# A change to a kernel

A Trainium2 kernel in raw Bass. Each change is traced through the code before it is run; then its result is given, and at the end why.

## The inputs

From the reference program:

~~~python
D_MODEL = 1024
BATCH = 1
SEQ = 256
DEPTH = 2
MIX_WIDTH = D_MODEL
SSD_HEADS = 8
SSD_HEAD_DIM = 64
SSD_INNER = SSD_HEADS * SSD_HEAD_DIM
SSD_GROUPS = 2
SSD_STATE = 128
SSD_CONV = 4
SSD_CHUNK = 256
SSD_XBC = SSD_INNER + 2 * SSD_GROUPS * SSD_STATE
SC_HEADS = 4
SC_HEAD_DIM = 64
SC_WIDTH = SC_HEADS * SC_HEAD_DIM
SC_CONV = 3
NSA_HEADS = 4
NSA_HEAD_DIM = 64
NSA_WIDTH = NSA_HEADS * NSA_HEAD_DIM
NSA_KV = NSA_HEAD_DIM
CMP_BLOCK = 32
CMP_STRIDE = 16
CMP_HIDDEN = 128
SEL_BLOCK = 64
SEL_TOPK = 16
SEL_LOCAL = 2
WINDOW = 512
Q_BLOCK = 128
ROPE_THETA = 10000.0
D_FF = 2752
FFN_CONV = 3
EPS = 1e-6
NEG = -1e30
FORCE = 1e9
IN_SIZES = (SSD_INNER, SSD_XBC, SSD_HEADS, SC_WIDTH, SC_WIDTH, SC_WIDTH, NSA_WIDTH,
            NSA_KV, NSA_KV, NSA_KV, NSA_KV, NSA_KV, NSA_KV, 3 * NSA_HEADS)
N_IN = sum(IN_SIZES)
GRID_W = 64
CTX_LEN = 256
N_MIXERS = 4
N_MOD = 9
D_FF_2 = 2816
ROPE_BASE = 10000.0
ROPE_DIM = 64
NEG_INF = -1e30
MLA_HEADS = 8
MLA_Q_RANK = 512
MLA_NOPE = 128
def setup_inputs(seed=0):
    out = dict(first_inputs(seed))
    for name, value in second_inputs(seed + 1).items():
        if name != "x":
            out[name + "_2"] = value
    return out
def setup_inputs(seed=0):
    import zlib
    import numpy as np
    out = dict(_drawn_inputs(seed))
    spreads = {}
    factors = {'ssd_d': 5.875,
     'ssd_norm_w': 3.509,
     'cmp_k_pos': 8.0,
     'cmp_v_pos': 8.0,
     'ffn_norm_w': 3.17,
     'ffn_conv_b': 3.16,
     'final_norm_w': 2.776,
     'mod_b_2': 2.872,
     'norm_g_2': 8.0,
     'final_norm_g_2': 2.802,
     'mla_q_norm_2': 8.0,
     'mla_kv_norm_2': 8.0,
     'swa_sink_2': 8.0}
    for name, (base, spread) in spreads.items():
        noise = np.random.default_rng([zlib.crc32(name.encode()), seed]).standard_normal(out[name].shape)
        drawn = base * np.exp(spread * noise) if base else spread * noise
        out[name] = jnp.asarray(drawn.astype(out[name].dtype))
    for name, factor in factors.items():
        out[name] = (out[name] * factor).astype(out[name].dtype)
    return out
~~~

## The kernel

This version passes the check below. Parts that the changes do not touch are left out, as marked.

~~~python
from contextlib import ExitStack
import concourse.bass as bass
import numpy as np
from concourse import mybir
F32 = mybir.dt.float32
F32R = mybir.dt.float32r
ALU = mybir.AluOpType
ACT = mybir.ActivationFunctionType
AXX = mybir.AxisListType.X
P = 128
DM = 1024
KD = DM // P
T = 256
# ... lines 14 to 16 left out
HEADS, HDIM, GROUPS, STATE = 8, 64, 2, 128
INNER = HEADS * HDIM
XBC = INNER + 2 * GROUPS * STATE
SC = 256
FF1, FF1_TILES = 2752, 22
CMP_BLOCK, CMP_STRIDE, N_CMP = 32, 16, 15
TM = HEADS + 64 + 64 + 12
U_KCVC, U_VCKC, U_KS, U_KW, U_Q, U_SCB, U_SCC, U_SCH, U_XBC, U_Z, U_TILES = 0, 1, 2, 3, 4, 6, 8, 10, 12, 20, 24
PAD = 3
UW = PAD + T
FF2_TILES = 22
N_MOD = 9
MLA_HEADS, SWA_HEADS, SWA_KV = 8, 16, 4
RAW = 4
HALVES = 2
PANEL = 2048
# ... lines 33 to 38 stand in the diff
CHUNKS = LAYERS * N_MOD * KD
STAGES = []
for _l in range(LAYERS):
    STAGES += [(f"l{_l}_in", 13, PANEL), (f"l{_l}_out", 4, PANEL), (f"l{_l}_up", FF1_TILES, PANEL),
               (f"l{_l}_down", 2 * KD, DOWN)]
def ffn_stages(name):
    return [(name + "_up0", HALF_FF, PANEL), (name + "_down0", KD, DOWN),
            (name + "_up1", HALF_FF, PANEL), (name + "_down1", KD, DOWN)]
STAGES += ffn_stages("m0a") + [("mla_down", 4, PANEL), ("mla_o", 4, PANEL)] + ffn_stages("m0b") + ffn_stages("m1a")
STAGES += [("swa_qkv", 7, PANEL), ("swa_o", 4, PANEL), ("m1b_up", FF2_TILES, PANEL), ("m1b_down", 2 * KD, DOWN)]
WIDTH = {name: width for name, _, width in STAGES}
IN_ORDER = (0, 1, 2, 3, 7, 8, 9, 10, 11, 12, 5, 6, 4)
PAIR_W = 1536
DOWN_ORDER, PAIR_ORDER = (2, 0, 1, 3), (1, 0)
FIRST = {"mla_down": DOWN_ORDER[0:2]}
# ... lines 54 to 64 left out
for _name, _steps in ([("l0_down", [*range(0, 14, 2), 13, 15]), ("l1_in", IN_ORDER[6:9:2]), ("l1_out", range(1, 2)),
                       ("l1_down", range(0, 8, 2))]
                      + [("m0a_up0", range(HALF_FF)), ("m0a_down0", range(4)), ("m0a_up1", range(HALF_FF)),
                         ("m0b_up0", range(HALF_FF)), ("m0b_up1", range(HALF_FF)),
                         ("m1a_up0", range(HALF_FF)), ("m1a_up1", range(7))]):
# ... lines 70 to 87 left out
for _k, (_name, _n, _) in enumerate(ORDER):
# ... lines 89 to 95 left out
    out, at = {}, 0
# ... lines 97 to 100 left out
PARAMS, PARAM_W = table(
    [(f"{n}{l}", w) for l in range(LAYERS) for n, w in (
        ("attn_norm", KD), ("ffn_norm", KD), ("conv_w", 32), ("conv_b", 8), ("dt_bias", HEADS), ("a_log", HEADS),
        ("d_skip", 4), ("ssd_norm", 4), ("sc_w", 6), ("pos", CMP_BLOCK), ("k_w2", P), ("v_w2", 64),
# ... lines 105 to 112 left out
        self.at = {}
    def take(self, name, n):
        base = self.at.get(name, 0)
        self.at[name] = base + n
# ... lines 117 to 142 left out
def two_blocks(nc, xT, ctxT, params_d, consts_d, weights, out_d):
    ctx = ExitStack()
    with ctx:
        bytes_at = [nc.sbuf_base + 31 & ~31]
        def sb(name, shape, dt=F32, at=None):
            off = bytes_at[0] if at is None else at
            size = 4 * int(np.prod(shape[1:])) + 31 & ~31
            if at is None:
                bytes_at[0] += size
            assert off + size <= nc.sbuf_usable_end, name
            return nc.alloc_sbuf_tensor_at("sb_" + name, shape, dt, offset=off)
        sems = {}
        def S(name):
            if name not in sems:
                sems[name] = ctx.enter_context(nc.semaphore(name))
            return sems[name]
        raw = [sb(f"raw{s}", [P, PANEL]) for s in range(RAW)]
        w_hi = [sb(f"w_hi{s}", [P, PANEL], F32R) for s in range(HALVES)]
# ... lines 161 to 183 stand in the diff
        modT = sb("modT", [P, LAYERS * N_MOD * KD, 2])
        cond = sb("cond", [P, 2, DM])
        sq = sb("sq", [P, 2, 2 * T])
        sq_sum = sb("sq_sum", [P, 2 * T])
        eps = sb("eps", [P, 1])
        eps_squared = sb("eps_squared", [P, 1])
        first_gain = sb("first_gain", [P, KD])
        root_warm = sb("root_warm", [P, 1])
        gate_shift = sb("gate_shift", [P, 2])
        rstd = sb("rstd", [P, 2 * T])
        inv = {n: sb(f"inv{n}", [P, P]) for n in (1024, 512, 256)}
        A = bytes_at[0]
        bytes_at[0] += 12288
        sbS = sb("sbS", [P, 2, 512], at=A)
        sbP = sb("sbP", [P, 2, 512], at=A + 4096)
# ... lines 199 to 205 stand in the diff
        sil = sb("sil", [P, 2, 2 * T], at=A)
        prod = sb("prod", [P, 2 * T], at=A + 4096)
        ucv = sb("ucv", [P, 2, 2, 2 + T], at=A + 6144)
        products = sb("products", [P, DM], at=A + 6144)
        raw_end = [sb(f"raw_end_{n}", [P, RAW_W], F32R, at=A + 6144 + 2048 * i) for i, n in enumerate(("hi", "lo"))]
        cond_diag = sb("cond_diag", [P, 2, 512], at=A + 4096)
        cva = sb("cva", [P, 2, 2, T], at=H)
        raw_last = [sb(f"raw_last_{n}", [P, T], F32R, at=H + 4096 + 1024 * i) for i, n in enumerate(("hi", "lo"))]
        swS = sb("swS", [P, 2, 2, 512], at=A)
        swr = sb("swr", [P, 2, 2 * T], at=A)
        nPC = sb("nPC", [P, 2, 2, 16])
        hid_parts = sb("hid_parts", [P, P])
        pick = sb("pick", [P, 2, N_CMP])
        stat = sb("stat", [P, 2, 32])
# ... lines 220 to 223 left out
        hid = sb("hid", [P, 2, N_CMP])
        kc = sb("kc", [P, 2, N_CMP])
        vc = sb("vc", [N_CMP, 64])
# ... lines 227 to 231 left out
            at, w = CONSTS[name]
            return consts[:, at + a:at + (w if b is None else b)]
        def region(at, *shape):
            n = int(np.prod(shape))
            v = mid[:, at:at + n]
            return (v.rearrange("p (a b) -> p a b", a=shape[0]) if len(shape) == 2 else v), at + n
        ident = con("ident")
        U, at = region(0, U_TILES, UW)
        xc, at = region(at, 8, T)
        xdt, at = region(at, 2, INNER)
        yss = U[:, 0:4, PAD:UW]
        nsa_y = U[:, 4:6, PAD:UW]
        krq, at = region(at, 4, T)
        tm, at = region(at, 2, TM)
# ... lines 246 to 252 stand in the diff
            qn, at = region(at, 2, 512)
            qr, at = region(at, 512)
            qrot, at = region(at, T)
            kn, at = region(at, 2, 512)
            vv, at = region(at, 4, T)
            pairs.append((qn, qr, qrot, kn, vv))
# ... lines 259 to 265 stand in the diff
        def latent_low(k):
            return lat_lo[k // 3][:, k % 3, :]
        def pair_bank(p, t):
            return bank[2 + (7 * p + t) % 2]
        def rot_bank(p):
            return pair_bank(p, 6) if p else bank[5]
        def lat_unit(u):
            p, b = u // 4, u % 4
            return p, b, slice(b * P, (b + 1) * P), 512 if b < 2 else T
        def h_of(N):
            return h_wide if N > T else h_thin
        def raw_of(k, shifted=False):
# ... lines 278 to 285 stand in the diff
        def ctx_scaled(k):
            return sil[:, k % 2, k // 2 % 2 * T:k // 2 % 2 * T + T]
        def part_bank(m, s):
            return bank[6] if (m, s) == (KD - 2, 1) else bank[4] if s else bank[4 + m % 2]
        def out_bank(m):
            return bank[(0, 2, 3, 4, 5, 6, 0, 2)[m]]
        def in_bank(j):
            return bank[j % 2 if j < 10 else 0]
        halves = (slice(0, 64), slice(64, P))
        def nsa_unit(u):
            i, b = u // 2, u % 2
            return i, b, slice(b * P, (b + 1) * P), (b + 1) * P
        def swa_unit(u):
            return u // 2, u % 2, slice(u % 2 * P, (u % 2 + 1) * P), halves
        def streams(n):
# ... lines 301 to 303 left out
        def _(sp):
            for half in range(2):
                sp.dma_start(res[:, 4 * half:4 * half + 4, 0:T], xT[:, 4 * half:4 * half + 4, :]).then_inc(S(f"x_in{half}"), 16)
            sp.dma_start(params[:, :], params_d).then_inc(S("params_in"), 16)
            sp.sem_inc(S("raw_free"), RAW)
            for k, (name, n, width) in enumerate(ORDER):
# ... lines 310 to 320 left out
            sp.dma_start(out_d, normed_f[:, :, 0:T]).then_inc(S("stored"), 16)
# ... lines 322 to 339 left out
        def _(pe):
# ... lines 341 to 409 left out
            def first_panels(name, order, ready, sums):
                ws = {}
                for s in order:
                    at = slice(s * T, (s + 1) * T)
                    for n in range(2):
                        if s == order[0]:
                            ws[n] = panel(name, FIRST.get(name, (0, 1))[n])
                        for k in range(KD):
                            if n == 0:
                                ready(s, k)
                            for half in range(2):
                                last = mm3(bank[2 * n + half][:, at], cols(ws[n], (half * KD + k) * P),
                                           both(h_wide, slice(None), k, at), k == 0, k == KD - 1)
# ... lines 423 to 426 left out
            def project_by_stream(name, ready):
                b = take("res_done", KD + 2)
                sums = norm_by_stream()
                h = h_wide
# ... lines 431 to 437 left out
                                pe.wait_ge(S("res_done"), b + KD - 1)
                            elif m >= 2 and s == 0:
                                pe.wait_ge(S("res_done"), b + m - 1)
                            for k in range(KD):
                                if m == s == 0:
                                    ready(k)
                                last = mm3(o[:, at], cols(w, (t * KD + k) * P), both(h, slice(None), k, at),
                                           k == 0, k == KD - 1)
                                if s == 1 and t == 0 and k == 4:
                                    sums(0)
                            if n < KD // 2 - 1:
                                last.then_inc(S("panels_used" if t else "half_panel"), 1)
                            else:
                                last.then_inc(S("panels_used" if s and t else "part_done"), 1)
                return sums
# ... lines 453 to 459 stand in the diff
                for m in range(KD):
                    ws.append(panel(name, m))
                    if m >= 2:
                        pe.wait_ge(S("res_done"), b + m - 1)
                    for k in range(HALF_FF):
                        if m == 0 and k in (0, HALF_FF - 1):
                            pe.wait_ge(S("ff_mid"), mid_base + HALF_FF - (0 if k else 1))
                        last = tile(m, ws[m], k, slice(0, 2 * T if m < KD - 2 else T))
                    last.then_inc(S("panels_used" if m < KD - 2 else "part_done"), 1)
                for m in (KD - 2, KD - 1):
                    if m == KD - 1:
                        pe.wait_ge(S("res_done"), b + KD - 1)
                    for k in range(HALF_FF):
                        last = tile(m, ws[m], k, slice(T, 2 * T), 1)
# ... lines 474 to 477 left out
            def project(name, N, ready):
                b = take("res_done", KD)
                h = h_of(N)
                for n in range(KD // 2):
                    w = panel(name, n)
                    for t in range(2):
                        m = 2 * n + t
                        if m >= 2:
                            pe.wait_ge(S("res_done"), b + m - 1)
                        for k in range(KD):
                            if m == 0:
                                ready(k)
                            last = mm3(bank[4 + t][:, 0:N], cols(w, (t * KD + k) * P), both(h, slice(None), k),
                                       k == 0, k == KD - 1)
# ... lines 492 to 498 stand in the diff
                    m, part = n // per, n % per
                    if part == 0 and m >= 2:
                        pe.wait_ge(S("res_done"), b + m - 1)
                    for k in range(HALF_FF):
                        if n < per and k in (0, HALF_FF - 2, HALF_FF - 1):
                            pe.wait_ge(S("ff_mid"), mid_base + part * HALF_FF + (k + 1 if k else HALF_FF - 2))
                        last = mm3(bank[4 + m % 2][:, 0:N], cols(w, k * P),
                                   both(f, slice(None), part * HALF_FF + k),
                                   part == 0 and k == 0, part == per - 1 and k == HALF_FF - 1)
                    last.then_inc(S("panels_used"), 1)
            def up(name, count, N, sem, ready=None, first=0):
                b = take(sem, count)
                h = h_of(N)
                for n in range(first, count):
# ... lines 513 to 515 left out
                    for half in range(2):
                        o = bank[2 * (n % 2) + half][:, 0:N]
                        for k in range(KD):
                            if ready and n == half == 0:
                                ready(k)
                            last = mm3(o, cols(w, (half * KD + k) * P), both(h, slice(None), k), k == 0, k == KD - 1)
                    last.then_inc(S("panels_used"), 1)
                return b
            def ffn1_raw(l):
# ... lines 525 to 527 left out
                def step(n, w, half, k, start):
                    return mm3(bank[1 - n % 2][:, half * T:(half + 1) * T], cols(w, (half * KD + k) * P),
                               [x[:, 0:T] for x in raw_of(k)], start, k == KD - 1)
                for n in range(FF1_TILES):
# ... lines 532 to 534 left out
                    if n == 0:
                        for half in range(2):
                            for k in range(KD - 1):
                                ready(k)
                                step(n, w, half, k, half == k == 0)
                            if half == 0:
                                norm(KD, T, 1024)
                        ready(KD - 1)
                    for half in range(2):
                        for k in range(KD) if n else (KD - 1,):
                            last = step(n, w, half, k, k == 0)
                    last.then_inc(S("panels_used"), 1)
            def ffn2_raw(name):
                ready = split_input(T)
                b = take("ff_mid", FF2_TILES)
                def step(n, w, half, k):
                    return mm3(bank[2 * (n % 2) + half][:, 0:RAW_W], cols(w, (half * KD + k) * P),
                               [x[:, :] for x in raw_of(k, True)],
                               k == 0, k == KD - 1)
                for n in range(FF2_TILES):
# ... lines 555 to 557 left out
                    if n == 0:
                        pe.wait_ge(S("shift_split"), 1)
                        for half in range(2):
                            for k in range(KD - 1):
                                ready(k)
                                step(n, w, half, k)
                            if half == 0:
                                norm(KD, T, 1024)
                        ready(KD - 1)
                    for half in range(2):
                        for k in range(KD) if n else (KD - 1,):
                            last = step(n, w, half, k)
                    last.then_inc(S("panels_used"), 1)
                down(name + "_down", T, b)
            def ffn2_wide(name, sums, order=(0, 1)):
                first_panels(name + "_up0", order, stream_input(order), sums)
                b = up(name + "_up0", HALF_FF, 2 * T, "ff_mid", first=2)
                down(name + "_down0", 2 * T, b)
                b = up(name + "_up1", HALF_FF, 2 * T, "ff_mid")
                return down_by_stream(name + "_down1", b)
            def mixers(l):
                L = f"l{l}"
                ready = split_input(T)
                h = h_thin
# ... lines 582 to 606 left out
                for i, t in enumerate((U_KCVC, U_KS, U_Q, U_Q + 1)):
# ... lines 608 to 627 left out
                for i in range(CMP_BLOCK // 2):
                    for c in range(2):
                        rows, at = 64 * c + 32 * (i % 2), (16 * c + i) * N_CMP
                        last = mm(bank[6][rows:rows + 32, 0:P], tpos[:, at:at + 32], ws[c][:, i * P:(i + 1) * P], i < 2, i >= 14)
# ... lines 632 to 641 left out
                mm(bank[6][:, P:P + 2 * N_CMP], hid_parts[:, :], pick[:, :, :].rearrange("p c n -> p (c n)"),
# ... lines 643 to 645 left out
                mm(bank[6][:, 160:160 + N_CMP], par(f"k_w2{l}"), hid[:, 0, :], True, True)
                mm(bank[6][0:N_CMP, 192:256], hid[:, 1, :], par(f"v_w2{l}"), True, True).then_inc(S("cmp_kv"), 1)
# ... lines 648 to 663 left out
                for g in range(GROUPS):
# ... lines 665 to 669 left out
                def spread(t):
# ... lines 671 to 674 left out
                    for h2, at in enumerate((0, 32)):
# ... lines 676 to 678 left out
                def head_pair(t):
# ... lines 680 to 682 left out
                    o, p = bank[6 + t % 2], decays[t % 2]
                    for kb, to, at in ((0, slice(0, T), slice(0, T)), (1, slice(P, T), slice(T, 384))):
                        for h2, rows in enumerate(halves):
# ... lines 686 to 688 left out
                def scores(u):
# ... lines 690 to 694 left out
                    for r in range(2):
                        for h2, rows in enumerate(halves):
                            mm(bank[2 + h2][:, r * W:(r + 1) * W], krq[rows, 2 + i, qs], krq[rows, r ^ h2, 0:W], True, True)
                    mm(bank[1][:, 0:2 * N_CMP], krq[:, 2 + i, qs], kc[:, :, :].rearrange("p h n -> p (h n)"), True,
                       True).then_inc(S("nsa_scored"), 1)
                def flips(u):
# ... lines 701 to 709 left out
                    for h2 in range(2):
                        pe.wait_ge(S("nsa_probs"), 2 * (n0 + u) + h2 + 1)
                        nc.tensor.transpose(bank[6 + u % 2][0:N_CMP, (1 + h2) * P:(2 + h2) * P], nPC[:, u % 2, h2, 0:N_CMP], ident)
# ... lines 713 to 716 left out
                def product(u):
# ... lines 718 to 720 left out
                    for h2, rows in enumerate(halves):
                        mm(o[rows, 0:P], vc[:, :], nPCT[0:N_CMP, h2, :], True, False)
                    for c in range(2 * b + 2):
                        branch, kb = divmod(c, b + 1)
                        for h2, rows in enumerate(halves):
# ... lines 726 to 800 left out
            h = h_wide
# ... lines 802 to 870 left out
            def lat_scores(u):
# ... lines 872 to 879 left out
                if b < 2:
                    for h2, rows in enumerate(halves):
                        mm(bank[h2][:, 0:T], qrot[rows, q], key_rope[rows, 0:T], False, False)
                for h2, rows in enumerate(halves):
# ... lines 884 to 926 left out
            def rotate(g):
                if g >= 2:
                    pe.wait_ge(S("swa_rope"), g - 1)
                for t in range(2):
                    turn = mm(bank[6 + g % 2][:, t * T:(t + 1) * T], con("rot"),
                              sq_q[:, 2 * g + t, :] if g < 4 else sq_k[:, 2 * t, 0:T], True, True)
                turn.then_inc(S("swa_rot"), 1)
            def swa_scores(u):
# ... lines 935 to 940 left out
                for a, x in ((0, sq_qrot), (T, sq_q)):
                    for h2, rows in enumerate(heads):
# ... lines 943 to 998 left out
            def swa_products(u):
# ... lines 1000 to 1005 left out
                for c in range(4):
                    for h2, rows in enumerate(heads):
# ... lines 1008 to 1021 left out
        def _(act):
# ... lines 1023 to 1091 left out
            def enter(after, tools, shift, first=True, x_done=None, c_half=None):
                _, part, root = tools
                b = take("norm_scaled", 2 * KD)
                def tile(n):
# ... lines 1096 to 1098 left out
                    run(h_wide[0][:, k, at], normed_f[:, k, at], ACT.Identity, bias=mod(*shift, k, s)).then_inc(S("norm_high"), 1)
# ... lines 1100 to 1121 left out
            def high_input(N, shift=None, K=KD):
# ... lines 1123 to 1125 left out
                for k in range(K):
                    for s, at in streams(N):
                        n += 1
                        act.wait_ge(S("norm_scaled"), b + n)
                        if shift:
                            last = run(h[:, k, at:at + T], normed_f[:, k, at:at + T], ACT.Identity,
                                       bias=mod(*shift, k, s))
                        else:
                            last = run(h[:, k, at:at + T], normed_f[:, k, at:at + T], ACT.Copy)
# ... lines 1135 to 1153 left out
                    ahead()
                    tile(2 * n + 1)
                sweep(name, KD // 2, body, after, defer=True)
                high(after, 1)
                root()
                nc.scalar.preload_act_table(ACT.Silu)
            def project(name, N, after):
                tile = res_square(N)
                def body(n, ahead):
                    ahead()
                    tile(2 * n)
                    tile(2 * n + 1)
                sweep(name, KD // 2, body, after, defer=True)
            def ffn1(l, after):
                name = f"l{l}"
# ... lines 1169 to 1175 stand in the diff
                def ctx_square(k):
                    if k == 0:
                        act.wait_ge(S("ctx_in"), 16)
                    if k > 2:
                        act.wait_ge(S("sq_added"), ctx_adds + k - 2)
                    out = sq_sum if k == 0 else sq[:, k % 2, :]
                    run(out[:, T:2 * T], res[:, k, T:2 * T], ACT.Square).then_inc(S("norm_sq"), 1)
                def gated(n):
                    act.wait_ge(S("gate_ready"), g + n + 1)
                    run(sil[:, n % 2, 0:T], cva[:, n % 2, 0, :], ACT.Silu).then_inc(S("gate_act"), 1)
                def mid_high(n):
                    act.wait_ge(S("product_ready"), p + n + 1)
                    run(fh[:, n, :], prod[:, n % 2 * T:(n % 2 + 1) * T], ACT.Copy).then_inc(S("mid_high"), 1)
                def tile(n, ahead):
                    j = n % 2
# ... lines 1191 to 1194 left out
                    for half in range(2):
                        w, c = (params[:, w0 + 8 * n + 4 * half + i:w0 + 8 * n + 4 * half + i + 1] for i in (2, 3))
                        last = run(cva[:, j, half, :], ucv[:, j, half, 2:2 + T], ACT.Identity, scale=w, bias=c)
# ... lines 1198 to 1210 left out
            def down_to_streams(name, after):
# ... lines 1212 to 1223 left out
                def body(n, ahead):
# ... lines 1225 to 1228 left out
                    if 7 <= n < 7 + KD:
                        k = n - 7
                        act.wait_ge(S("norm_scaled"), sc + k + 1)
                        run(h_wide[0][:, k, T:2 * T], ctx_scaled(k), ACT.Identity,
# ... lines 1233 to 1242 left out
                for k in range(KD):
                    act.wait_ge(S("norm_scaled"), sc + KD + k + 1)
                    run(h_wide[0][:, k, 0:T], normed_f[:, k, 0:T], ACT.Identity,
# ... lines 1246 to 1268 left out
            def ffn2_wide(name, after, shift, **kw):
                up2(name + "_up0", HALF_FF, 2 * T, name + "_down0")
                down(name + "_down0", 2 * T, name + "_up1", last=False)
                up2(name + "_up1", HALF_FF, 2 * T, name + "_down1")
# ... lines 1273 to 1277 left out
            def mixers(l):
# ... lines 1279 to 1323 left out
                run(hid[:, :, :], bank[6][:, P:P + 2 * N_CMP].rearrange("p (c n) -> p c n", c=2),
# ... lines 1325 to 1342 left out
                def ssd_gap(t):
# ... lines 1344 to 1346 left out
                    for h2 in range(2):
                        hh, p, src = 2 * t + h2, decays[t % 2], bank[2 + 2 * (t % 2) + h2]
# ... lines 1349 to 1351 left out
                def ssd_exp(t):
                    act.wait_ge(S("ssd_gap"), d + t + 1)
                    p = decays[t % 2][:, :, :]
                    run(p, p, ACT.Exp, scale=-1.0).then_inc(S("ssd_exp"), 1)
                def exps(u):
# ... lines 1357 to 1362 left out
                    for h2 in range(2):
                        p = nPC[:, q, h2, 0:N_CMP]
                        last = run(p, p, ACT.Exp, bias=s[:, 6 + 3 * h2:7 + 3 * h2], scale=0.125)
                    last.then_inc(S("nsa_exp"), 1)
                def copies(u):
# ... lines 1368 to 1373 left out
                    run(nPCT[0:N_CMP, :, :], bank[6 + u % 2][0:N_CMP, P:3 * P].rearrange("p (h t) -> p h t", h=2),
# ... lines 1375 to 1379 left out
                def nsa_high(i):
                    act.wait_ge(S("nsa_out"), n0 + 2 * i + 2)
                    run(h_thin[0][:, 6 + i, :], nsa_y[:, i, :], ACT.Copy).then_inc(S("mix_high"), 1)
# ... lines 1383 to 1413 left out
                for i in range(2):
                    act.wait_ge(S("sc_ready"), 2 * l + i + 1)
                    run(h_thin[0][:, 4 + i, :], sct[:, i, :], ACT.Copy).then_inc(S("mix_high"), 1)
# ... lines 1417 to 1421 left out
                for k in range(4):
                    act.wait_ge(S("ssd_scaled"), high_y + k + 1)
                    run(h_thin[0][:, k, :], yss[:, k, :], ACT.Copy).then_inc(S("ssd_high"), 1)
# ... lines 1425 to 1507 left out
            def lat_high(u):
                p, _, q, _ = lat_unit(u)
                act.wait_ge(S("lat_prod"), u + 1)
                run(h_wide[0][:, 2 * p:2 * p + 2, q], bank[6 + u % 2][:, 0:T].rearrange("p (h t) -> p h t", h=2),
# ... lines 1512 to 1534 left out
            def swa_panel(n):
                panel_done("swa_qkv", n)
                if n < 4:
                    last = run(sq_q[:, 2 * n:2 * n + 2, :], bank[n % 2][:, :].rearrange("p (a t) -> p a t", a=2), ACT.Copy)
# ... lines 1539 to 1565 left out
            def swa_high(u):
                i, _, q, _ = swa_unit(u)
                act.wait_ge(S("swa_prod"), u + 1)
                run(h_thin[0][:, i, q], bank[6 + u % 2][:, 0:P], ACT.Copy).then_inc(S("swa_high"), 1)
# ... lines 1570 to 1582 left out
        def _(dve):
# ... lines 1584 to 1640 left out
            def low_input(gain, shift=None):
# ... lines 1642 to 1644 left out
                for n in range(KD + 2):
                    if n < KD:
                        V.scalar_tensor_tensor(normed_f[:, n, 0:T], res[:, n, 0:T], gain(n), rstd[:, 0:T], ALU.mult,
                                               ALU.mult).then_inc(S("norm_scaled"), 1)
                    if n >= 2:
                        k = n - 2
                        dve.wait_ge(S("norm_high"), b + k + 1)
                        input_low(normed_f[:, k, 0:T], h_thin, k, slice(0, T), shift and mod(*shift, k, 0))
                return done
            def input_low(f, h, k, at, shift):
                hi, lo = (x[:, k, at] for x in h)
                if shift is None:
                    ins = V.tensor_tensor(lo, f, hi.bitcast(F32), ALU.subtract)
                else:
                    ins = V.scalar_tensor_tensor(lo, f, shift, hi.bitcast(F32), ALU.add, ALU.subtract)
                ins.then_inc(S("norm_split"), 1)
            def enter(after, gate_of, gain, shift, landed, first=True, x_done=None, c_half=None):
# ... lines 1662 to 1672 left out
                def scaled(n):
                    s, k = divmod(n, KD)
                    at = slice(s * T, (s + 1) * T)
                    V.scalar_tensor_tensor(normed_f[:, k, at], res[:, k, at], gain(k, s), rstd[:, at], ALU.mult,
                                           ALU.mult).then_inc(S("norm_scaled"), 1)
                def split_low(n):
# ... lines 1679 to 1681 left out
                    input_low(normed_f[:, k, at], h_wide, k, at, mod(*shift, k, s))
# ... lines 1683 to 1716 left out
            def normed(K, N, src, dst, gain, sem):
# ... lines 1718 to 1721 left out
            def split(hi, lo, src):
                link(V.tensor_copy(hi, src))
                return V.tensor_tensor(lo, src, hi.bitcast(F32), ALU.subtract)
# ... lines 1725 to 1744 left out
            def down(name, N, after, gate_of=None, last=True):
                per = 2 * T // N
                def body(n, ahead):
                    if n % per == per - 1:
                        panel_done(name, n)
                        add_tile(n // per, N, gate_of)
                    ahead()
                sweep(name, KD * per, body, after, defer=last)
            def ffn1(l, after):
                name = f"l{l}"
                link(V.memset(ucv[:, :, :, 0:2], 0.0))
                cb = take("conv_begun", FF1_TILES)
                ga = take("gate_act", FF1_TILES)
                mh = take("mid_high", FF1_TILES)
# ... lines 1759 to 1765 stand in the diff
                                    ALU.mult).then_inc(S("product_ready"), 1)
                def mid_low(n):
                    dve.wait_ge(S("mid_high"), mh + n + 1)
                    V.tensor_tensor(fl[:, n, :], prod[:, n % 2 * T:(n % 2 + 1) * T], fh[:, n, :].bitcast(F32),
                                    ALU.subtract).then_inc(S("ff_mid"), 1)
                def tile(n, ahead):
                    j = n % 2
                    panel_done(name + "_up", n)
                    r = rstd[:, 0:T].unsqueeze(1).to_broadcast([P, 2, T])
                    V.tensor_tensor(ucv[:, j, :, 2:2 + T], bank[1 - j][:, :].rearrange("p (a t) -> p a t", a=2), r,
                                    ALU.mult).then_inc(S("up_evac"), 1)
                    if n >= 2:
                        mid_low(n - 2)
                    ahead()
# ... lines 1780 to 1782 left out
                    for tap in (1, 0):
                        for half in (1, 0):
                            c = cva[:, j, half, :]
                            w = params[:, w0 + 8 * n + 4 * half + tap:w0 + 8 * n + 4 * half + tap + 1]
                            ins = V.scalar_tensor_tensor(c, ucv[:, j, half, tap:tap + T], w, c, ALU.mult, ALU.add)
                            ins.then_inc(S("dve_tap" if tap or half else "gate_ready"), 1)
# ... lines 1789 to 1800 left out
            def down_to_streams(name, after):
# ... lines 1802 to 1805 left out
                def split_low(n):
                    k, at = n % KD, slice(T, 2 * T) if n < KD else slice(0, T)
                    dve.wait_ge(S("norm_high"), b + n + 1)
                    input_low(ctx_scaled(k) if n < KD else normed_f[:, k, at], h_wide, k, at, mod(0, 0, k, 1 if n < KD else 0))
# ... lines 1810 to 1831 left out
                low(after, 1)
                dve.wait_ge(S("rms_done"), c + 2)
                link(V.reciprocal(rstd[:, 0:T], rstd[:, 0:T]))
                for n in range(KD + 2):
                    if n < KD:
                        V.scalar_tensor_tensor(normed_f[:, n, 0:T], res[:, n, 0:T], first_gain[:, n:n + 1], rstd[:, 0:T],
                                               ALU.mult, ALU.mult).then_inc(S("norm_scaled"), 1)
                    if n >= 2:
                        split_low(KD + n - 2)
                dve.wait_ge(S("rms_done"), c + 3)
                link(V.reciprocal(rstd[:, T:2 * T], rstd[:, T:2 * T]))
                for k in range(KD):
                    V.scalar_tensor_tensor(res[:, k, 0:T], res[:, k, 0:T], par("final1", k, k + 1), rstd[:, T:2 * T],
                                           ALU.mult, ALU.mult).then_inc(S("final1"), 1)
                dve.wait_ge(S("final1"), KD)
# ... lines 1847 to 1853 stand in the diff
                        dve.wait_ge(S("ff_mid"), mb + n)
                    v, g = bank[2 * (n % 2) + 1][:, 0:N], sil[:, n % 2, 0:N]
                    V.tensor_tensor(prod[:, 0:N], g, v, ALU.mult)
                    link(V.tensor_tensor(fh[:, n, :], g, v, ALU.mult))
                    V.tensor_tensor(fl[:, n, :], prod[:, 0:N], fh[:, n, :].bitcast(F32),
                                    ALU.subtract).then_inc(S("ff_mid"), 1)
                    ahead()
                sweep(name, count, tile, after)
            def shift_columns(l, c):
                q = (l * N_MOD + c) * KD
                hi, lo = (x[:, :, T:RAW_W] for x in raw_in)
                link(V.tensor_copy(hi, modT[:, q:q + KD - 1, :]))
                V.tensor_tensor(lo, modT[:, q:q + KD - 1, :], hi.bitcast(F32), ALU.subtract)
                hi, lo = (x[:, T:RAW_W] for x in raw_end)
                link(V.tensor_copy(hi, modT[:, q + KD - 1, :]))
                V.tensor_tensor(lo, modT[:, q + KD - 1, :], hi.bitcast(F32), ALU.subtract).then_inc(S("shift_split"), 1)
            def project_raw(name, after, gain, gate_of=None, at=None):
# ... lines 1871 to 1873 left out
                def raw_low(k):
                    dve.wait_ge(S("norm_high"), b + k + 1)
                    hi, lo = (x[:, 0:T] for x in raw_of(k, gate_of))
                    V.scalar_tensor_tensor(lo, res[:, k, 0:T], gain(k), hi.bitcast(F32), ALU.mult,
# ... lines 1878 to 1881 left out
                    if n:
                        raw_low(2 * n - 1)
                    if n == KD // 2 - 1:
                        raw_low(2 * n)
                    panel_done(name, n)
                    add_tile(2 * n + 1, T, gate_of, at)
                    if n < KD // 2 - 1:
                        raw_low(2 * n)
                    if (name, 1) in IN_TWO_GOES and 1 <= n <= 2:
                        mod_part(name, 1, n - 1)
                    ahead()
                sweep(name, KD // 2, body, after, defer=True)
                raw_low(KD - 1)
                low(after, 1)
                rms(KD, T)
# ... lines 1897 to 1903 stand in the diff
                    if n:
                        dve.wait_ge(S("ff_mid"), mb + n)
                    gate_bank, value_bank = bank[2 * (n % 2)], bank[2 * (n % 2) + 1]
                    V.tensor_copy(gate_shift[:, n % 2:n % 2 + 1], gate_bank[:, T:T + 1])
                    V.tensor_tensor(sil[:, n % 2, T:2 * T], gate_bank[:, 0:T], rstd[:, 0:T],
                                    ALU.mult).then_inc(S("gate_scaled"), 1)
                    link(V.tensor_tensor(v, value_bank[:, 0:T], rstd[:, 0:T], ALU.mult))
                    if n == 0:
                        ahead()
                    dve.wait_ge(S("gate_act"), ga + n + 1)
                    g, shift = sil[:, n % 2, 0:T], value_bank[:, T:T + 1]
                    V.scalar_tensor_tensor(prod[:, 0:T], v, shift, g, ALU.add, ALU.mult)
                    link(V.scalar_tensor_tensor(fh[:, n, :], v, shift, g, ALU.add, ALU.mult))
                    V.tensor_tensor(fl[:, n, :], prod[:, 0:T], fh[:, n, :].bitcast(F32),
                                    ALU.subtract).then_inc(S("ff_mid"), 1)
# ... lines 1919 to 1923 left out
            def ffn2_wide(name, l, c, after, shift, **kw):
                up2(name + "_up0", HALF_FF, 2 * T, name + "_down0")
                mod_half(l, c)
                down(name + "_down0", 2 * T, name + "_up1", (l, c), last=False)
                up2(name + "_up1", HALF_FF, 2 * T, name + "_down1")
# ... lines 1929 to 1948 left out
            def mixers(l):
# ... lines 1950 to 1953 left out
                V.memset(tpos[:, CMP_BLOCK * N_CMP:], 0.0)
# ... lines 1955 to 1987 left out
                def turned(x, bank_at):
# ... lines 1989 to 1991 left out
                    rs = ropet[:, 0, :].rearrange("p (a t) -> p a t", a=2)
                    xs = ropet[:, 1, :].rearrange("p (a t) -> p a t", a=2)
# ... lines 1994 to 1999 left out
                def keys():
# ... lines 2001 to 2003 left out
                    if l == 0:
                        parts = ident.rearrange("p (c j n) -> p c j n", c=2, j=2)
                        V.memset(kc[:, :, :], 0.0)
                        V.tensor_tensor(pick[:, :, :], parts[:, :, 0, 0:N_CMP], parts[:, :, 1, 0:N_CMP], ALU.add)
                    low_rows, high_rows = halves
                    V.tensor_tensor(kvr[low_rows, :], rs[low_rows, 0, :], xs[low_rows, 0, :], ALU.add)
                    V.tensor_tensor(kvr[high_rows, 0:T - 1], rs[low_rows, 0, 1:T], xs[low_rows, 0, 1:T], ALU.add)
                    V.tensor_copy(kvv[low_rows, :], U[high_rows, U_KCVC, PAD:UW])
                    V.tensor_copy(kvv[high_rows, 0:T - 1], U[high_rows, U_KCVC, PAD + 1:UW])
# ... lines 2013 to 2015 left out
                    for c, kv in enumerate((kvr, kvv)):
                        tok = kv[:, :].rearrange("p (n j) -> p j n", j=CMP_STRIDE)
                        for half in range(2):
                            i = slice(8 * half, 8 * half + 8)
                            ps = par(f"pos{l}", 16 * c, 16 * c + 16)[:, i].unsqueeze(2).to_broadcast([P, 8, N_CMP])
                            ins = V.tensor_tensor(tpos_of[:, c, i, :], tok[:, 0:CMP_STRIDE:2, half:half + N_CMP], ps,
# ... lines 2022 to 2031 left out
                def short_conv(t):
                    cc = U[:, U_SCC + t, :]
                    w = par(f"sc_w{l}", 3 * t, 3 * t + 3)
                    o = sct[:, t, :]
# ... lines 2036 to 2040 left out
                def short_gate(t):
                    dve.wait_ge(S("in_evac"), e + 13)
                    V.tensor_tensor(sct[:, t, :], sct[:, t, :], U[:, U_SCB + t, PAD:UW], ALU.mult).then_inc(S("sc_ready"), 1)
# ... lines 2044 to 2074 left out
                for h2, rows in enumerate(halves):
                    V.tensor_copy(kc[rows, h2, :], bank[6][rows, 160:160 + N_CMP])
                V.tensor_copy(vc[:, :], bank[6][0:N_CMP, 192:256]).then_inc(S("kv_ready"), 1)
# ... lines 2078 to 2091 left out
                def maxes(u):
# ... lines 2093 to 2099 left out
                    for h2 in range(2):
                        ins = V.tensor_tensor_reduce(nPC[:, q, h2, 0:N_CMP], bank[1][:, N_CMP * h2:N_CMP * h2 + N_CMP],
                                                     cadd[:, b, 0:N_CMP], 1.0, -3e38, ALU.add, ALU.max, s[:, 3 * h2:3 * h2 + 1])
                    link(ins)
                    V.tensor_scalar(s[:, 6:12], s[:, 0:6], -0.125, None, ALU.mult).then_inc(S("nsa_max"), 1)
                def probs(u):
# ... lines 2106 to 2108 left out
                    for h2 in range(2):
                        p = nPC[:, q, h2, 0:N_CMP]
                        ins = V.tensor_tensor_reduce(p, p, keep[:, b, 0:N_CMP], 1.0, 0.0, ALU.mult, ALU.add,
# ... lines 2112 to 2117 left out
                    for h2 in range(2):
                        p = nPC[:, q, h2, 0:N_CMP]
# ... lines 2120 to 2124 left out
                def decay_scores(g):
                    dve.wait_ge(S("cb_ready"), 2 * l + g + 1)
                    V.tensor_tensor(cbT[:, g, 0:T], bank[6 + g][:, 0:T], tri[:, 0, :], ALU.mult)
                    link(V.tensor_tensor(cbT[:, g, T:384], bank[6 + g][:, T:384], tri[:, 1, P:T], ALU.mult))
                def mats(t):
                    dve.wait_ge(S("ssd_exp"), d + t + 1)
                    p = decays[t % 2][:, :, :]
                    c = cbT[:, t // 2, :].unsqueeze(1).to_broadcast([P, 2, 384])
# ... lines 2133 to 2138 left out
                def mixed_low(n):
                    src, k = (sct[:, n, :], 4 + n) if n < 2 else (nsa_y[:, n - 2, :], 4 + n)
                    dve.wait_ge(S("mix_high"), 4 * l + n + 1)
                    V.tensor_tensor(h_thin[1][:, k, :], src, h_thin[0][:, k, :].bitcast(F32),
# ... lines 2143 to 2187 left out
                for k in range(4):
                    dve.wait_ge(S("ssd_high"), y2 + k + 1)
                    V.tensor_tensor(h_thin[1][:, k, :], yss[:, k, :], h_thin[0][:, k, :].bitcast(F32),
# ... lines 2191 to 2200 left out
            for half in range(2):
                dve.wait_ge(S(f"x_in{half}"), 16)
# ... lines 2203 to 2207 left out
            normed(2, 2 * T, lambda k: lat[:, 4 + k, :], lambda k: lat[:, 4 + k, :],
# ... lines 2209 to 2212 left out
            def latent_split(k, hi, n, sem):
                dve.wait_ge(S(hi), n + 1)
# ... lines 2215 to 2250 left out
            def lat_low(u):
                p, _, q, _ = lat_unit(u)
                dve.wait_ge(S("lat_high"), u + 1)
                V.tensor_tensor(h_wide[1][:, 2 * p:2 * p + 2, q], bank[6 + u % 2][:, 0:T].rearrange("p (h t) -> p h t", h=2),
                                h_wide[0][:, 2 * p:2 * p + 2, q].bitcast(F32), ALU.subtract).then_inc(S("lat_low"), 1)
# ... lines 2256 to 2290 left out
            def swa_rope(g):
                dve.wait_ge(S("swa_rot"), g + 1)
                rot = bank[6 + g % 2][:, :].rearrange("p (a t) -> p a t", a=2)
                rope(sq_qrot[:, 2 * g:2 * g + 2, :], sq_q[:, 2 * g:2 * g + 2, :], rot, con("cos2"), con("sin2"), 2,
# ... lines 2295 to 2337 left out
            def swa_low(u):
                i, _, q, _ = swa_unit(u)
                dve.wait_ge(S("swa_high"), u + 1)
                V.tensor_tensor(h_thin[1][:, i, q], bank[6 + u % 2][:, 0:P], h_thin[0][:, i, q].bitcast(F32),
# ... lines 2342 to 2358 left out
            normed(KD, T, lambda k: res[:, k, 0:T], lambda k: normed_f[:, k, 0:T], lambda k: par("final2", k, k + 1),
                   "final_out")
def tiles_of(w):
    K, M = w.shape
    k, m = -(-K // P), -(-M // P)
    full = np.zeros((k * P, m * P), np.float32)
    full[:K, :M] = w
# ... lines 2366 to 2379 left out
def constants():
    c = np.zeros((P, CONST_W), np.float32)
    def put(name, v):
        at, w = CONSTS[name]
# ... lines 2384 to 2391 left out
    half = 32
    inv1 = f32(1.0) / (f32(10000.0) ** (np.arange(half, dtype=f32) / f32(half)))
# ... lines 2394 to 2405 left out
    end = np.arange(16) * CMP_STRIDE + CMP_BLOCK - 1
# ... lines 2407 to 2411 left out
def kernel(**inputs):
# ... lines 2413 to 2417 left out
        at, w = PARAMS[name]
# ... lines 2419 to 2426 left out
    for l in range(LAYERS):
# ... lines 2428 to 2434 left out
        w[f"l{l}_cmp"] = np.stack([a[n][l].reshape(CMP_BLOCK // 2, 2, 64, P).transpose(1, 2, 0, 3).reshape(P, PANEL)
# ... lines 2436 to 2449 left out
        put(f"pos{l}", np.concatenate([a[n][l].reshape(CMP_BLOCK // 2, 2, 64).transpose(1, 2, 0).reshape(P, -1)
# ... lines 2451 to 2456 left out
        for j, s in enumerate("ab"):
# ... lines 2458 to 2463 left out
            else:
                for part in range(2):
                    w[f"m{l}{s}_up{part}"] = gv[part * HALF_FF:(part + 1) * HALF_FF]
# ... lines 2467 to 2510 left out
~~~

## The check

Each version is built for the chip and then run in the instruction-level simulator with its race detector on. The run must end, and the outputs must be finite and agree with the reference within bounds. A version can fail by a data race, a semaphore race, a deadlock, NaN or inf, wrong values, a read of memory that it has not written, or a refusal by the build. The simulator fills memory that was never written with NaN and refuses most reads of bytes that still belong to an earlier tile.

## Change 1, to the kernel above

~~~diff
--- before.py
+++ after.py
@@ -33,6 +33,9 @@
 HALF_FF = 11
 DOWN = HALF_FF * P
 RAW_W = T + 2
+ROW_H, ROW_HX = 2 * T + 2, T + 2
+ROW_F, ROW_FX = 2 * T + 4, T + 2
+H_PART, HX_PART, F_PART = (4 * n + 31 & ~31 for n in (KD * ROW_H, KD * ROW_HX, HALF_FF * ROW_F))
 MODW = 1
 MOD_PANELS = LAYERS * N_MOD * DM // MODW
 MOD_FIRST, MOD_COUNT = {"mod": 0}, {"mod": MOD_PANELS}
@@ -161,23 +164,25 @@
         w_lo = [sb(f"w_lo{s}", [P, PANEL], F32R) for s in range(HALVES)]
         res = sb("res", [P, KD, 2 * T])
         H = bytes_at[0]
-        bytes_at[0] += 32768
-        h_wide = [sb(f"h_{n}", [P, KD, 2 * T], F32R, at=H + 16384 * i) for i, n in enumerate(("hi", "lo"))]
-        h_thin = [sb(f"hx_{n}", [P, KD, T], F32R, at=H + 8192 * i) for i, n in enumerate(("hi", "lo"))]
-        raw_in = [sb(f"raw_{n}", [P, KD - 1, RAW_W], F32R, at=H + 16384 + 7232 * i) for i, n in enumerate(("hi", "lo"))]
-        ropet = sb("ropet", [P, 2, 2 * T], at=H + 16384)
-        cbT = sb("cbT", [P, GROUPS, 384], at=H + 20480)
-        tpos = sb("tpos", [P, CMP_BLOCK * N_CMP + 20], at=H + 23552)
+        bytes_at[0] += 2 * H_PART
+        h_wide = [sb(f"h_{n}", [P, KD, ROW_H], F32R, at=H + H_PART * i)[:, :, 0:2 * T] for i, n in enumerate(("hi", "lo"))]
+        h_thin = [sb(f"hx_{n}", [P, KD, ROW_HX], F32R, at=H + HX_PART * i)[:, :, 0:T] for i, n in enumerate(("hi", "lo"))]
+        H2 = H + 2 * HX_PART
+        raw_in = [sb(f"raw_{n}", [P, KD - 1, RAW_W], F32R, at=H2 + 7232 * i) for i, n in enumerate(("hi", "lo"))]
+        ropet = sb("ropet", [P, 2, 2 * T], at=H2)
+        cbT = sb("cbT", [P, GROUPS, 384], at=H2 + 4096)
+        tpos = sb("tpos", [P, CMP_BLOCK * N_CMP + 20], at=H2 + 7168)
         tpos_of = tpos[:, 0:CMP_BLOCK * N_CMP].rearrange("p (c i n) -> p c i n", c=2, i=CMP_BLOCK // 2)
-        kvr = sb("kvr", [P, T], at=H + 25600)
-        kvv = sb("kvv", [P, T], at=H + 28672)
-        sct = sb("sct", [P, 2, T], at=H + 26624)
+        kvr = sb("kvr", [P, T], at=H2 + 9216)
+        kvv = sb("kvv", [P, T], at=H2 + 12288)
+        sct = sb("sct", [P, 2, T], at=H2 + 10240)
         M = bytes_at[0]
-        bytes_at[0] += 4 * 22 * 512
-        f_hi = sb("f_hi", [P, HALF_FF * 512], F32R, at=M)
-        f_lo = sb("f_lo", [P, HALF_FF * 512], F32R, at=M + 4 * HALF_FF * 512)
-        mid = sb("mid", [P, 22 * 512], at=M)
-        normed_f = sb("normed", [P, KD, 2 * T], at=M)
+        bytes_at[0] += 2 * F_PART
+        f_wide = [sb(f"f_{n}", [P, HALF_FF, ROW_F], F32R, at=M + F_PART * i)[:, :, 0:2 * T] for i, n in enumerate(("hi", "lo"))]
+        f_thin = [sb(f"fx_{n}", [P, 2 * HALF_FF, ROW_FX], F32R, at=M + F_PART * i)[:, :, 0:T]
+                  for i, n in enumerate(("hi", "lo"))]
+        mid = sb("mid", [P, F_PART // 2], at=M)
+        normed_f = sb("normed", [P, KD, ROW_F], at=M)[:, :, 0:2 * T]
         first_squares = sb("first_squares", [P, KD, T], at=M + 16384)
         params = sb("params", [P, PARAM_W])
         consts = sb("consts", [P, CONST_W])
@@ -199,7 +204,7 @@
         sbPT = sb("sbPT", [P, 2, 512], at=A + 8192)
         nP = sb("nP", [P, 2, 2, 512], at=A)
         nPT = sb("nPT", [P, 2, 512], at=A + 8192)
-        decays = [sb(f"decays{i}", [P, 2, 384], at=H + at) for i, at in enumerate((16384, 29696))]
+        decays = [sb(f"decays{i}", [P, 2, 384], at=H2 + at) for i, at in enumerate((0, 13312))]
         latP = sb("latP", [P, 2, 2, 512], at=A)
         latPT = sb("latPT", [P, 2, 512], at=A + 8192)
         q_scale = sb("q_scale", [P, 3, 4])
@@ -246,7 +251,7 @@
         acsT, at = region(at, T)
         nPCT, at = region(at, 2, P)
         lat_hi = sb("lat_hi", [P, 6, 512], F32R, at=M)
-        lat_lo = [sb(f"lat_lo{i}", [P, 3, 512], F32R, at=H + 16384 * i + 10240) for i in range(2)]
+        lat_lo = [sb(f"lat_lo{i}", [P, 3, 512], F32R, at=H + H_PART * (i + 1) - 3 * 4 * 512) for i in range(2)]
         key_rope, at = region(6 * 512, 512)
         pairs = []
         for _ in range(2):
@@ -259,7 +264,7 @@
         lat, _ = region(7 * 512 + 3840, 6, 512)
         swP = sb("swP", [P, 2, 2, 512], at=M)
         swPT = sb("swPT", [P, 2, 2, 512], at=M + 8192)
-        sq_q, at = region(KD * 2 * T, 8, T)
+        sq_q, at = region(KD * ROW_F, 8, T)
         sq_qrot, at = region(at, 8, T)
         sq_k, at = region(at, SWA_KV, 512)
         sq_v, at = region(at, 4, T)
@@ -278,8 +283,8 @@
             if k == KD - 1:
                 return raw_end if shifted else raw_last
             return [x[:, k, :] for x in raw_in]
-        def hidden(half, N):
-            return half[:, :].rearrange("p (n t) -> p n t", t=N)
+        def hidden(N):
+            return f_wide if N > T else f_thin
         def mod(l, c, k, s):
             q = (l * N_MOD + c) * KD + k
             return modT[:, q, s:s + 1]
@@ -453,7 +458,7 @@
             def down_by_stream(name, mid_base):
                 b = take("res_done", KD + 2)
                 sums = norm_by_stream()
-                f = [hidden(x, 2 * T) for x in (f_hi, f_lo)]
+                f = hidden(2 * T)
                 def tile(m, w, k, at, s=0):
                     return mm3(part_bank(m, s)[:, at], cols(w, k * P), both(f, slice(None), k, at), k == 0, k == HALF_FF - 1)
                 ws = []
@@ -492,7 +497,7 @@
                         last.then_inc(S("panels_used" if t else "half_panel"), 1)
             def down(name, N, mid_base):
                 b = take("res_done", KD)
-                f = [hidden(x, N) for x in (f_hi, f_lo)]
+                f = hidden(N)
                 per = 2 * T // N
                 for n in range(KD * per):
                     w = panel(name, n)
@@ -1169,7 +1174,7 @@
                 u = take("up_evac", FF1_TILES)
                 p = take("product_ready", FF1_TILES)
                 g = take("gate_ready", FF1_TILES)
-                fh = hidden(f_hi, T)
+                fh = hidden(T)[0]
                 w0 = PARAMS[f"ffn_conv{l}"][0]
                 if l == LAYERS - 1:
                     ctx_adds = take("sq_added", KD - 2)
@@ -1759,7 +1764,7 @@
                 take("ff_mid", FF1_TILES)
                 steps = take("dve_tap", 3 * FF1_TILES)
                 w0 = PARAMS[f"ffn_conv{l}"][0]
-                fh, fl = hidden(f_hi, T), hidden(f_lo, T)
+                fh, fl = hidden(T)
                 def product(n):
                     dve.wait_ge(S("gate_act"), ga + n + 1)
                     V.tensor_tensor(prod[:, n % 2 * T:(n % 2 + 1) * T], sil[:, n % 2, 0:T], cva[:, n % 2, 1, :],
@@ -1847,7 +1852,7 @@
             def up2(name, count, N, after):
                 ga = take("gate_act", count)
                 mb = take("ff_mid", count)
-                fh, fl = hidden(f_hi, N), hidden(f_lo, N)
+                fh, fl = hidden(N)
                 def tile(n, ahead):
                     dve.wait_ge(S("gate_act"), ga + n + 1)
                     if n:
@@ -1897,7 +1902,7 @@
             def ffn2_raw(name, l, c):
                 ga = take("gate_act", FF2_TILES)
                 mb = take("ff_mid", FF2_TILES)
-                fh, fl = hidden(f_hi, T), hidden(f_lo, T)
+                fh, fl = hidden(T)
                 v = prod[:, T:2 * T]
                 def tile(n, ahead):
                     panel_done(name + "_up", n)
~~~

### Trace

1. Hunks in order.
   - Constants: ROW_H, ROW_HX, ROW_F, ROW_FX, H_PART, HX_PART and F_PART are added.
   - Layout: h_wide, h_thin and normed_f get padded rows and become slices. f_hi/f_lo become f_wide/f_thin. ropet, cbT, tpos, kvr, kvv, sct and raw_in move to H2. `mid` has F_PART // 2 words.
   - decays: base becomes H2, offsets 0 and 13312.
   - lat_lo: offset becomes the end of each H part minus 6144.
   - sq_q: region starts at KD * ROW_F.
   - `hidden(N)` returns the pair f_wide or f_thin.
   - Six users (PE down_by_stream and down, ACT ffn1, DVE ffn1, up2, ffn2_raw) take the new form.
   - No semaphore, PSUM bank or wait changes.

2. Sizes. T = 256, so the rows are 514, 258, 516 and 258 words. H_PART: 4·8·514 = 16448, a multiple of 32. HX_PART: 4·8·258 = 8256, also a multiple. F_PART: 4·11·516 = 22704, rounded to 22720. `4 * n + 31 & ~31` parses as (4n+31) & ~31, as intended. f_thin has 22·258 = 5676 words, the same 22704 bytes. The second half starts at M + 22720, past the first. The H area grows by 128 bytes and the M area by 384, 512 in all. The params and consts widths are partly left out, so no total can be formed; the growth is small.

3. Does each H2 resident fit? H2 = H + 16512 and the area ends at H + 32896, leaving 16384 bytes, as before. ropet 0..4096, cbT 4096..7168, tpos 7168..9168 (500 words), kvr 9216..10240, sct 10240..12288, kvv 12288..13312, decays1 13312..16384. Relative positions equal the old ones. raw_in: 7·258·4 = 7224 under the 7232 step, ending at 14464. h_thin ends at 2·8256 = 16512 = H2, so raw_in or ropet beside a live h_thin stays disjoint.

4. ropet against h_wide[1]. Formerly ropet lay exactly on rows 0 and 1. Now it is H+16512..20608, while row 2 of h_wide[1] starts at 16448 + 4112 = 20560, a new overlap of 48 bytes. Can both be live? The printed ropet user is mixers, which binds `h = h_thin`. MLA and SWA use h_wide, and swr at A has the shape of a rope temporary there. A ropet use during MLA would already have collided with rows 0 and 1, pair 0's output; row 2 belongs to pair 1, which comes later. The MLA rope body is left out. The printed lines show no overlapping life.

5. lat_lo. i=0 gives H + 16448 − 6144 = H+10304..16448. In h_wide[0], row 4 ends at 4·2056 + 2048 = 10272, below 10304, so pairs 0 and 1 and row 4 stay clear. Row 5 is 10280..12328, inside latent row 0 (10304..12352) but for its front. Row 6 starts at 12336 and touches the last 16 bytes of latent row 0; row 7 starts at 14392 and touches 8 bytes of latent row 1.
   Does that move a hazard earlier? `h_wide[0][:, 2 * p:2 * p + 2, q]` writes row 5 at p=2 and rows 6 and 7 together at p=3. Latent row 0 was already overwritten at p=2, and row 1 by the same p=3 instruction through row 6. Nothing becomes earlier. i=1 is identical relative to H + H_PART.

6. Streams overlapping in M. down_by_stream finishes with m = 6, 7 reading `slice(T, 2 * T)` of f_wide while DVE's scaled may already write `normed_f[:, k, at]` for stream 0. f_wide[0] and normed_f both sit at M. With unlike strides this would race: at stride 514, normed row 7 would drift 14 words against f row 7. normed_f uses ROW_F = 516, the same stride. Row 0: normed words 0..255 against f words 256..511. Row 7: 3612..3867 against 3868..4123. Disjoint for every k. f_wide[1] starts at byte 22720, past normed_f's 16512. The shared ROW_F closes this.

7. The same question in H: project_by_stream reads h_wide stream 1 while enter writes stream 0 through the same slices. Same tensor and stride, disjoint columns. cva (H..H+4096) and raw_last (H+4096..6144) did not move. raw_last lies on h_thin[0] rows 3 to 5 (row 3 starts at 3096 and ends at 4120, so a 24-byte tail is new). When is raw_last's lo written? `raw_low(KD - 1)` follows the sweep over all projection panels. The writer of its hi part is in ACT lines left out; it needs res tile 7, produced by the last panel, whose matmuls end the h_thin reads. The new tail is covered by the same order.

8. first_squares stays at M + 16384, word 4096. normed_f now reaches 7·516 + 512 = 4124 words, so columns 484..511 of row 7 fall on first_squares. The first norm uses `normed_f[:, n, 0:T]`, whose row 7 ends at word 3868, below 4096. The T:2T columns are written only in the second block's wide norms, and the name points at the first input's squares alone. Its users are left out, but no printed line keeps it live that late.

9. Regions. sq_q 4128..6176, sq_qrot ..8224, sq_k ..10272, sq_v ..11296, under mid's 11360 words. swP and swPT end at byte 16384, below sq_q at 16512. Pairs: 3584 + 2·3840 = 11264. lat 7424..10496. Mixers: U ends at 6216, xc 8264, xdt 9288, krq 10312, tm 10608; these did not change and mid is larger.

10. Shapes in the users. down with N = T has per = 2 and indexes `part * HALF_FF + k` up to 21; f_thin has 22 rows. With N = 2T the index ends at 10 and f_wide has 11. `fh[:, n, :]` is 256 or 512 wide, matching prod and the matmul's bank slice. `hidden(T)[0]` in ACT is the hi view that DVE unpacks first. The dtype remains F32R, so `.bitcast(F32)` is unchanged.

11. Legality. h_wide, h_thin and normed_f are now views rather than handles; U, also a view, is indexed the same way. Row steps are whole words within a partition and rows start 8-byte aligned (2056, 1032, 2064). The Trainium skill's SBUF page asks that operands start at a multiple of their element size, which holds. The output DMA of `normed_f[:, :, 0:T]` was row-strided already. A left-out line that flattened rows or still named f_hi would break the build; none is printed, and every printed `hidden` call was converted.

12. Uninitialised pads. All views are cut to 2*T or T, so the pad words are never operands through them. `mid` regions overlay pads but write their own words before reading.

13. Weighing. The riskiest new access is the stream-0 write of normed_f under PE's stream-1 reads of f_wide, closed by `sb("normed", [P, KD, ROW_F], at=M)`. Next come the few-byte overlaps of ropet and lat_lo, which bring no earlier clobber on the printed lines. Residual risk lies in left-out users and unseen space. The forecast is that the version passes.

Verdict before the run: it passes the check (chance of passing: 87 in 100).

### Result

The version passed the check. It also gave the right result on a Trainium2 chip.

## Why change 1 passed

A near version failed with a data race:

~~~text
RaceCondition: Single-core race (core 0)
WRITE(sb_normed_75) without proper synchronization with prior op READ(sb_mid_74) which is PE instruction #11542, but this WRITE is only synchronized with PE instructions through #11493.
Prior Instruction I-13677 :  PE Matmult wait:S[swa_evac]>=1 out=[dt.float32@bank6_set:[[512, 128], [1, 256]]] in=[dt.float32@sb_mid_74_set+4096:[[11264, 128], [1, 256]], dt.float32@sb_consts_78_set+640:[[3266, 128], [1, 128]]] start_tensor_calc=True stop_tensor_calc=True tile_size=(128, 128) tile_position=(0, 0) 
[cut]
~~~

From that version to this one:

~~~diff
--- before.py
+++ after.py
@@ -182,5 +182,5 @@
         f_thin = [sb(f"fx_{n}", [P, 2 * HALF_FF, ROW_FX], F32R, at=M + F_PART * i)[:, :, 0:T]
                   for i, n in enumerate(("hi", "lo"))]
-        mid = sb("mid", [P, 22 * 512], at=M)
+        mid = sb("mid", [P, F_PART // 2], at=M)
         normed_f = sb("normed", [P, KD, ROW_F], at=M)[:, :, 0:2 * T]
         first_squares = sb("first_squares", [P, KD, T], at=M + 16384)
@@ -265,5 +265,5 @@
         swP = sb("swP", [P, 2, 2, 512], at=M)
         swPT = sb("swPT", [P, 2, 2, 512], at=M + 8192)
-        sq_q, at = region(KD * 2 * T, 8, T)
+        sq_q, at = region(KD * ROW_F, 8, T)
         sq_qrot, at = region(at, 8, T)
         sq_k, at = region(at, SWA_KV, 512)
~~~

The risk is that padding stretches `normed_f` into what follows it in M. Row 7 now covers words 3612 to 4123 (7·516 + 512 = 4124), past the old start of `sq_q` at 8·512 = 4096. `sq_q, at = region(KD * ROW_F, 8, T)` starts it at 4128 instead. The chained regions then end at 11296, which the old `mid` of 11264 words cannot hold and `F_PART // 2` = 11360 can.

The near version kept both old lines. Its message names a PE read of `sb_mid` at +4096, 256 wide, after `swa_evac` reached 1. That fits `rotate(0)` reading `sq_q[:, 0, :]`, and its second operand fits `con("rot")`.

The unordered write is to `sb_normed`. Its instruction is cut. It is likely a row-7, second-stream write at words 3868 to 4123, sharing 28 words with the read, since the first stream's row 7 ends at 3867. Before the change row 7 ended at word 4095, so the two buffers were disjoint and needed no order.

The rule comes from the code's offsets and the message: a view that grows must not reach a neighbour that is still live, or that no wait or explicit drain orders with it.

The trace in hindsight. The forecast was right. One number is off: step 3 has `raw_in` ending at 14464, but its second tensor starts at 7232 and holds 7224 bytes, so it ends at 14456; the fit holds either way. Steps 8 and 9 hold the deciding numbers, 4124 and 4128, but never put them side by side. Step 8 tests the longer row only against `first_squares`. Step 9 checks only that `sq_q` fits `mid` and clears `swPT`. Step 13 ranks the shared stride of `normed_f` and `f_wide` first, a real risk, and misses the boundary that the near run shows to be live. Steps 4, 7 and 8 rested partly on left-out users of `ropet`, `raw_last` and `first_squares`, and step 12 on an unshown order of writes. The pass settles those doubts in the simulator, and the unformed space total of step 2. The chip run gave the right result.

To carry over. When rows of a buffer in hand-placed overlapping memory are padded, recompute its last word and compare it with the first word of every region laid after it, then check that the chained regions still fit their parent.
